# A change to a kernel

A Trainium2 kernel in Tile. Each change is traced through the code before it is run; then its result is given, and at the end why.

## The inputs

From the reference program:

~~~python
D_MODEL = 1024
BATCH = 1
SEQ = 2048
DEPTH = 1
GLA_WIDTH = D_MODEL // 2
DIFF_WIDTH = D_MODEL - GLA_WIDTH
GLA_HEADS = 4
GLA_DV = GLA_WIDTH // GLA_HEADS
GLA_DK = GLA_DV // 2
GLA_QK = GLA_HEADS * GLA_DK
GLA_GATE_RANK = 16
GLA_GATE_NORM = 16.0
GLA_CHUNK = 64
DIFF_HEADS = 4
DIFF_DV = DIFF_WIDTH // DIFF_HEADS
DIFF_DQK = DIFF_DV // 2
DIFF_QK = DIFF_HEADS * 2 * DIFF_DQK
Q_BLOCK = 128
ROPE_THETA = 10000.0
D_FF = 4 * D_MODEL
EPS = 1e-6
N_ADA = 6
PROJ_SIZES = (GLA_QK, GLA_QK, GLA_WIDTH, GLA_GATE_RANK, GLA_WIDTH, DIFF_QK, DIFF_QK, DIFF_WIDTH)
PROJ_WIDTH = sum(PROJ_SIZES)
kernel_name = "hybrid_gla_diffattn_parallel_block"
_drawn_inputs = setup_inputs
def setup_inputs(seed: int = 0) -> dict:
    key = jax.random.key(seed)
    ks = jax.random.split(key, 24)
    f32 = jnp.float32
    def nrm(k, shape, scale):
        return jax.random.normal(k, shape, f32) * scale
    def gain(k, shape):
        return 1.0 + 0.02 * jax.random.normal(k, shape, f32)
    offsets = jax.random.randint(ks[2], (BATCH, 1), 0, 1024, dtype=jnp.int32)
    positions = offsets + jnp.arange(SEQ, dtype=jnp.int32)[None, :]
    return {
        "x": nrm(ks[0], (BATCH, SEQ, D_MODEL), 1.0),
        "c": nrm(ks[1], (BATCH, D_MODEL), 1.0),
        "positions": positions,
        "ada_w": nrm(ks[3], (DEPTH, D_MODEL, N_ADA * D_MODEL), D_MODEL ** -0.5),
        "ada_b": nrm(ks[4], (DEPTH, N_ADA * D_MODEL), 0.02),
        "pre_norm_mix": gain(ks[5], (DEPTH, D_MODEL)),
        "post_norm_mix": gain(ks[6], (DEPTH, D_MODEL)),
        "w_in": nrm(ks[7], (DEPTH, D_MODEL, PROJ_WIDTH), D_MODEL ** -0.5),
        "gla_gate_w": nrm(ks[8], (DEPTH, GLA_GATE_RANK, GLA_QK), GLA_GATE_RANK ** -0.5),
        "gla_gate_b": nrm(ks[9], (DEPTH, GLA_QK), 0.1),
        "gla_norm": gain(ks[10], (DEPTH, GLA_DV)),
        "lambda_q1": nrm(ks[11], (DEPTH, DIFF_DQK), 0.1),
        "lambda_k1": nrm(ks[12], (DEPTH, DIFF_DQK), 0.1),
        "lambda_q2": nrm(ks[13], (DEPTH, DIFF_DQK), 0.1),
        "lambda_k2": nrm(ks[14], (DEPTH, DIFF_DQK), 0.1),
        "diff_norm": gain(ks[15], (DEPTH, DIFF_DV)),
        "w_out": nrm(ks[16], (DEPTH, D_MODEL, D_MODEL), D_MODEL ** -0.5),
        "pre_norm_mlp": gain(ks[17], (DEPTH, D_MODEL)),
        "post_norm_mlp": gain(ks[18], (DEPTH, D_MODEL)),
        "w_up": nrm(ks[19], (DEPTH, D_MODEL, D_FF), D_MODEL ** -0.5),
        "w_down": nrm(ks[20], (DEPTH, D_FF, D_MODEL), D_FF ** -0.5),
    }
def setup_inputs(seed=0):
    import zlib
    import numpy as np
    out = dict(_drawn_inputs(seed))
    spreads = {}
    factors = {'pre_norm_mix': 3.6,
     'post_norm_mix': 4.775,
     'gla_norm': 6.727,
     'lambda_k1': 4.77,
     'lambda_q2': 5.39,
     'lambda_k2': 7.916,
     'diff_norm': 8.0,
     'pre_norm_mlp': 5.91,
     'post_norm_mlp': 6.343}
    for name, (base, spread) in spreads.items():
        noise = np.random.default_rng([zlib.crc32(name.encode()), seed]).standard_normal(out[name].shape)
        drawn = base * np.exp(spread * noise) if base else spread * noise
        out[name] = __import__('jax').numpy.asarray(drawn.astype(out[name].dtype))
    for name, factor in factors.items():
        out[name] = (out[name] * factor).astype(out[name].dtype)
    return out
~~~

## The kernel

This version passes the check below. Parts that the changes do not touch are left out, as marked.

~~~python
import math
from contextlib import ExitStack
import concourse.bass as bass
import concourse.tile as tile
from concourse import mybir
from concourse.masks import make_identity
from concourse._compat import with_exitstack
F32 = mybir.dt.float32
F32R = mybir.dt.float32r
BF16 = mybir.dt.bfloat16
I32 = mybir.dt.int32
AF = mybir.ActivationFunctionType
ALU = mybir.AluOpType
AX = mybir.AxisListType
PSUM = bass.MemoryType.PSUM
DRAM = bass.MemoryType.DRAM
P = 128
S = 2048
D = 1024
NK = D // P
NH = 4
DFF = 4096
EPS = 1e-6
NT = S // 512
NTOK = S // P
LAM_INIT = 0.8 - 0.6 * math.exp(-0.3 * 0)
GNORM = 16.0
NEG = -3.0e38
HALVES = (64, 32, 16, 8, 4, 2, 1)
MIN_DECAY = 1.0e-17
# ... lines 31 to 33 left out
WL = 2
RA = 1.0
RB = 1.0
RC = 0.75
# ... lines 38 to 41 left out
MAGIC = 12582912.0
PI_LO = 3.1415925
@with_exitstack
def tile_hybrid_block(
    ctx, tc, x, c, pos, inv_freq, ada_w, ada_b, pre_mix, post_mix, w_in, w_lr,
    gate_w, gate_b, gla_norm, lams, diff_norm, w_out, pre_mlp, post_mlp, w_up, w_down, out,
):
    nc = tc.nc
    dram = ctx.enter_context(tc.tile_pool(name="dram", bufs=1, space=DRAM))
    const = ctx.enter_context(tc.tile_pool(name="const", bufs=1))
    kS = [dram.tile([4, P, S], F32, name=f"kS{h}") for h in range(2)]
    qS = [dram.tile([4, P, S], F32, name=f"qS{h}") for h in range(2)]
    vS = [dram.tile([P, NTOK, 2, P], F32, name=f"vS{q}") for q in range(2)]
    ropeS = [dram.tile([2, P, 512], F32, name=f"ropeS{t}") for t in range(NT)]
    gvS = [dram.tile([P, 4, 512], F32, name=f"gvS{t}") for t in range(NT)]
    sogS = [dram.tile([P, NH, 512], F32, name=f"sogS{t}") for t in range(NT)]
    mixS = [dram.tile([P, 4, 2 * NH, 2, P], F32, name=f"mixS{t}") for t in range(NT)]
    gtS = [dram.tile([1, D], F32, name=f"gtS{i}") for i in range(2)]
    xnS = [dram.tile([P, D], F32, name=f"xnS{i}") for i in range(NTOK)]
    x1S = [dram.tile([P, D], F32, name=f"x1S{i}") for i in range(NTOK)]
    ident = const.tile([P, P], F32, name="ident")
    make_identity(nc, ident)
    ones = const.tile([P, P], F32, name="ones")
    nc.vector.memset(ones, 1.0)
    tri = const.tile([P, P], F32, name="tri")
    nc.gpsimd.memset(tri, 1.0)
    nc.gpsimd.affine_select(out=tri, in_=tri, pattern=[[1, P]], compare_op=ALU.is_ge, fill=0.0,
                            base=0, channel_multiplier=-1)
    cst = const.tile([P, 4], F32, name="cst")
# ... lines 71 to 75 left out
    ccol = const.tile([P, NK], F32, name="ccol")
    nc.sync.dma_start(ccol, c)
    cols = const.tile([P, 48], F32, name="cols")
    prem = const.tile([P, 2, NK], F32, name="prem")
    postm = const.tile([P, 2, NK], F32, name="postm")
    gnc = const.tile([P, 2], F32, name="gnc")
    gbc = const.tile([P, 2], F32, name="gbc")
    ivf = const.tile([P, 1], F32, name="ivf")
    gw2 = const.tile([32, 2, P], F32, name="gw2")
    lamt = const.tile([P, 4, 64], F32, name="lamt")
    def load_consts():
        nc.sync.dma_start(cols, ada_b)
        nc.sync.dma_start(prem[:, 0, :], pre_mix)
        nc.sync.dma_start(prem[:, 1, :], pre_mlp)
        nc.sync.dma_start(postm[:, 0, :], post_mix)
        nc.sync.dma_start(postm[:, 1, :], post_mlp)
        nc.sync.dma_start(gnc[:, 0:1], gla_norm)
        nc.sync.dma_start(gnc[:, 1:2], diff_norm)
        nc.sync.dma_start(gbc, gate_b)
        nc.sync.dma_start(ivf, inv_freq)
        nc.sync.dma_start(gw2[0:16], gate_w)
        nc.sync.dma_start(gw2[16:32], gate_w)
        nc.sync.dma_start(lamt, lams.partition_broadcast(P))
    neglam = const.tile([P, 1], F32, name="neglam")
    ebt = const.tile([P, NT, 2, 4], F32, name="ebt")
    def rsqrt_col(pool, ss, n, inv_n, tag):
        y = pool.tile([P, n], F32, tag=tag + "y", name=tag + "y", bufs=2)
        nc.scalar.activation(y, ss, AF.Ln, scale=inv_n, bias=eps_c)
        nc.scalar.activation(y, y, AF.Exp, scale=-0.5)
        v = pool.tile([P, n], F32, tag=tag + "v", name=tag + "v", bufs=2)
        nc.vector.tensor_scalar(v, ss, inv_n, EPS, op0=ALU.mult, op1=ALU.add)
        w = pool.tile([P, n], F32, tag=tag + "w", name=tag + "w", bufs=2)
        nc.vector.tensor_tensor(w, y, y, op=ALU.mult)
        nc.vector.scalar_tensor_tensor(w, w, -0.5, v, op0=ALU.mult, op1=ALU.mult)
        r = pool.tile([P, n], F32, tag=tag + "r", name=tag + "r", bufs=2)
        nc.vector.scalar_tensor_tensor(r, w, 1.5, y, op0=ALU.add, op1=ALU.mult)
        return r
    def load_norm(src, xp, slots, on_act=False):
        xts = []
        ss = xp.tile([P, 4], F32, tag="nss", name="nss", bufs=2)
        for i in range(4):
            xt = xp.tile([P, D], F32, tag=slots[i][0], name="nx", bufs=slots[i][1])
            nc.sync.dma_start(xt, src[i])
            junk = xp.tile([P, D], BF16, tag="njunk", name="njunk", bufs=1)
            nc.scalar.activation(junk, xt, AF.Square, accum_out=ss[:, i:i + 1])
            xts.append(xt)
        r = rsqrt_col(xp, ss, 4, 1.0 / D, "nr")
        for i in range(4):
            if on_act:
                nc.scalar.activation(xts[i], xts[i], AF.Copy, scale=r[:, i:i + 1])
            else:
                nc.vector.tensor_scalar(xts[i], xts[i], r[:, i:i + 1], None, op0=ALU.mult)
        return xts
    def modulate(xts, a1, sh, hi, lo, tp, ttag, tb, pp, ptags):
        for k in range(NK):
            ps = pp.tile([P, 512], F32, tag=ptags[k % len(ptags)], name="ntr", bufs=2)
            for i in range(4):
                nc.tensor.transpose(ps[:, i * P:(i + 1) * P], xts[i][:, k * P:(k + 1) * P], ident)
            hf = tp.tile([P, 512], F32, tag=ttag, name="nhf", bufs=tb)
            nc.scalar.activation(hf, ps, AF.Identity, bias=sh[:, k:k + 1], scale=a1[:, k:k + 1])
            nc.vector.tensor_copy(hi[:, k, :], hf)
            eng = nc.gpsimd if k % 2 else nc.vector
            eng.tensor_tensor(lo[:, k, :], hf, hi[:, k, :].bitcast(F32), op=ALU.subtract)
    finished = set()
    def attention(tlist, sb, pw, pb, pp, tags, kb_, vb_, lag):
        steps = [(t, h, j) for t in tlist for h in range(NH) for j in range(4)]
        heads, qts, tiles, outs, rsd = {}, {}, {}, {}, {}
        dmask = sb.tile([P, 512], F32, tag="dmask", name="dmask", bufs=1)
        nc.gpsimd.memset(dmask, 0.0)
        nc.gpsimd.affine_select(out=dmask[:, 384:512], in_=dmask[:, 384:512], pattern=[[-1, P]],
                                compare_op=ALU.is_ge, fill=NEG, base=0, channel_multiplier=1)
        def rot_rows(src, h, n0, n):
            v = src[h // 2].rearrange("g (r m e) s -> (g r) m e s", m=2, e=2)
            return v[:, :, h % 2, n0:n0 + n]
        def load(step):
            t, h, j = step
            if (t, h) not in heads:
                Kc, Vc = [], []
                for ci in range(t + 1):
                    kt = sb.tile([P, 2, 512], F32R, tag="K", name="K", bufs=kb_)
                    nc.sync.dma_start(kt.bitcast(F32), rot_rows(kS, h, ci * 512, 512))
                    vt = sb.tile([P, 4, P], F32, tag="V", name="V", bufs=vb_)
# ... lines 158 to 161 left out
            if (t, h, j // 2) not in qts:
                q0 = 512 * t + 256 * (j // 2)
                qt = sb.tile([P, 2, 2, 256], F32R, tag="q", name="q", bufs=2)
# ... lines 165 to 169 left out
        def qk(step, ci):
            t, h, j = step
            Ps, nms, sums = tiles[step]
            Kc, qt = heads[t, h][0], qts[t, h, j // 2]
            qs = slice((j % 2) * P, (j % 2 + 1) * P)
            wd = 512 if ci < t else P * (j + 1)
            for m in range(2):
                ps = pp.tile([P, 512], F32, tag=tags["S"][0], name="S", bufs=tags["S"][1])
# ... lines 178 to 180 left out
                dst, nm = Ps[m][:, 512 * ci:512 * ci + wd], nms[m]
                init = None if ci == 0 else nm[:, ci - 1:ci]
                if ci < t:
                    nc.vector.tensor_scalar(dst, ps[:, :wd], -1.0, init, op0=ALU.mult, op1=ALU.min,
                                            accum_out=nm[:, ci:ci + 1])
                else:
                    nc.vector.tensor_tensor_reduce(out=dst, in0=ps[:, :wd], in1=dmask[:, 512 - wd:512],
                                                   op0=ALU.add, op1=ALU.min, scale=-1.0,
                                                   scalar=(3.0e38 if init is None else init),
                                                   accum_out=nm[:, ci:ci + 1])
        def softmax(step):
# ... lines 192 to 198 left out
            cf = sb.tile([P, 1], F32, tag="cf", name="cf", bufs=4)
# ... lines 200 to 202 left out
            if (t, h) not in rsd:
                rsd[t, h] = sb.tile([P, 4], F32, tag="rsd", name="rsd", bufs=3)
            nc.vector.tensor_copy(rsd[t, h][:, j:j + 1], sums[:, 1, 0:1])
        def pv(step, g):
            t, h, j = step
            pd, Vc = tiles[step][0][0], heads[t, h][1]
            if (t, h) not in outs:
                outs[t, h] = pp.tile([P, 4, P], F32, tag=tags["O"][0], name="O", bufs=tags["O"][1])
            nb = 4 * t + j + 1
            kbs = range(4 * g, min(4 * g + 4, nb))
            tp = pp.tile([P, 4, P], F32, tag=tags["T"][0], name="PT", bufs=tags["T"][1])
            for kb in kbs:
                nc.tensor.transpose(tp[:, kb % 4, :], pd[:, kb * P:(kb + 1) * P], ident)
            pt = sb.tile([P, 4, P], F32, tag="PTs", name="PTs", bufs=3)
# ... lines 217 to 220 left out
        def finish(t, h):
            finished.add((t, h))
            ops, rs1 = outs.pop((t, h)), rsd.pop((t, h))
            ss = sb.tile([P, 4], F32, tag="dss", name="dss", bufs=2)
            for j in range(4):
                junk = sb.tile([P, P], BF16, tag="djunk", name="djunk", bufs=1)
# ... lines 227 to 229 left out
            on = sb.tile([P, 4, P], F32, tag="don", name="don", bufs=1)
            nc.vector.tensor_tensor(on, ops, rr.unsqueeze(2).broadcast_to([P, 4, P]), op=ALU.mult)
            gps = pp.tile([P, 4, P], F32, tag=tags["T"][0], name="dps", bufs=tags["T"][1])
            for j in range(4):
                nc.tensor.transpose(gps[:, j, :], on[:, j, :], ident)
            mo = sb.tile([P, 4, 2, P], F32R, tag="dmo", name="dmo", bufs=1)
# ... lines 236 to 240 left out
        for s in range(n + lag):
            cur = steps[s] if s < n else None
            old = steps[s - lag] if s >= lag else None
            if cur is not None:
                for a in range(3):
                    load(steps[min(s + a, n - 1)])
                tiles[cur] = ([sb.tile([P, pw], F32, tag="P", name="P", bufs=pb) for _ in range(2)],
                              [sb.tile([P, 4], F32, tag="nm", name="nm", bufs=8) for _ in range(2)],
                              sb.tile([P, 2, 2], F32, tag="sums", name="sums", bufs=4))
# ... lines 250 to 263 left out
    c0 = ExitStack()
    cG = ExitStack()
    sb = c0.enter_context(tc.tile_pool(name="p0", bufs=2, side="left"))
    sg = cG.enter_context(tc.tile_pool(name="p0g", bufs=2, side="right"))
    cps = ExitStack()
    pp = cps.enter_context(tc.tile_pool(name="p0ps", bufs=1, space=PSUM))
    def ps_proj(name):
        return pp.tile([P, 512], F32, tag="A", name=name, bufs=2)
    def tA(name, dt=F32, shape=(P, 512)):
        return sb.tile(list(shape), dt, tag="tA", name=name, bufs=8)
    nc.scalar.preload_act_table_set("natural_log_exp_and_others")
    ca = const.tile([P, NK], F32, name="ca")
    nc.scalar.activation(ca, ccol, AF.Exp, scale=-1.0)
    nc.vector.tensor_scalar(ca, ca, 1.0, None, op0=ALU.add)
    nc.vector.reciprocal(ca, ca)
    nc.vector.tensor_tensor(ca, ca, ccol, op=ALU.mult)
    def rope_tables():
        angs = []
        for t in range(NT):
            pi = tA("posi", I32)
            nc.sync.dma_start(pi, pos[:, t * 512:(t + 1) * 512].partition_broadcast(P))
            ang = sg.tile([P, 512], F32, tag="nx", name="ang", bufs=4)
            nc.vector.tensor_copy(ang, pi)
            nc.vector.tensor_scalar(ang, ang, ivf, None, op0=ALU.mult)
            nn = tA("nn")
            nc.vector.tensor_scalar(nn, ang, 1.0 / (2 * math.pi), MAGIC, op0=ALU.mult, op1=ALU.add)
            nc.vector.tensor_scalar(nn, nn, -MAGIC, None, op0=ALU.add)
            for cc in (TWO_PI_1, TWO_PI_2, TWO_PI_3):
                nc.vector.scalar_tensor_tensor(ang, nn, -cc, ang, op0=ALU.mult, op1=ALU.add)
            nc.vector.tensor_scalar(ang, ang, PI_LO, -PI_LO, op0=ALU.min, op1=ALU.max)
            angs.append(ang)
            yield
        for t in range(NT):
            sn = sb.tile([P, 512], F32, tag="sinT", name="sn", bufs=2)
            tc.keep_in_program_order(nc.scalar.activation(sn, angs[t], AF.Sin))
            cn = sb.tile([P, 512], F32, tag="cosT", name="cn", bufs=2)
            tc.keep_in_program_order(nc.scalar.activation(cn, angs[t], AF.Abs))
            tc.keep_in_program_order(nc.scalar.activation(cn, cn, AF.Sin, scale=-1.0, bias=hpi_c))
            nc.gpsimd.dma_start(ropeS[t][0], cn)
            nc.gpsimd.dma_start(ropeS[t][1], sn)
        tc.keep_in_program_order(nc.scalar.preload_act_table_set("natural_log_exp_and_others"))
    def ada_chunk(j, acc=None):
        if acc is None:
            acc = sb.tile([P, D], F32, tag="adacc", name="adacc", bufs=1)
        for k in range(NK):
            raw = sb.tile([P, D], F32, tag="wraw", name="adaraw", bufs=3)
            nc.sync.dma_start(raw, ada_w[k * P:(k + 1) * P, j * D:(j + 1) * D])
            if k == 0:
                nc.vector.tensor_scalar(acc, raw, ca[:, 0:1], None, op0=ALU.mult)
            else:
                nc.vector.scalar_tensor_tensor(acc, raw, ca[:, k:k + 1], acc, op0=ALU.mult, op1=ALU.add)
            yield
        return acc
    def ada_cols(j, acc=None):
        acc = yield from ada_chunk(j, acc)
        ps = ps_proj("adaps")
        for b in range(NK):
            nc.tensor.matmul(ps[:, b:b + 1], acc[:, b * P:(b + 1) * P], ones[:, 0:1], start=True, stop=True)
        nc.vector.tensor_tensor(cols[:, j * NK:(j + 1) * NK], cols[:, j * NK:(j + 1) * NK], ps[:, 0:NK], op=ALU.add)
    def ada_gate(j, g):
        yield from ada_cols(j)
        gc = tA("gcol", F32, (P, NK))
        nc.vector.tensor_tensor(gc, cols[:, j * NK:(j + 1) * NK], postm[:, g, :], op=ALU.mult)
        yield
        ps = ps_proj("gtps")
        nc.tensor.transpose(ps[0:NK, 0:P], gc, ident)
        gr = tA("grow", F32, (NK, P))
        nc.vector.tensor_copy(gr, ps[0:NK, 0:P])
        nc.gpsimd.dma_start(gtS[g].rearrange("o (k p) -> (o k) p", p=P), gr)
    def make_a1(i, j):
        nc.vector.scalar_tensor_tensor(prem[:, i, :], cols[:, j * NK:(j + 1) * NK], 1.0, prem[:, i, :],
                                       op0=ALU.add, op1=ALU.mult)
    def ada_rest():
        yield from ada_gate(2, 0)
        yield from ada_cols(4)
        yield from ada_cols(3)
        make_a1(1, 4)
        yield from ada_gate(5, 1)
    def run(g, n=None):
        while n is None or n > 0:
            if next(g, run) is run:
                return False
            n = None if n is None else n - 1
        return True
    hT = {}
    NX = ([("nx", 4)] * 4, [("gin", 2), ("gin", 2), ("onm", 1), ("mo", 1)])
    def load_x(t):
        return load_norm([x[t * 512 + i * P:t * 512 + (i + 1) * P, :] for i in range(4)], sg, NX[t % 2], t == 0)
    def norm_in(t, xts=None, ptags="C"):
        hi = sb.tile([P, NK, 512], F32R, tag="hThi", name="hThi", bufs=2)
        lo = sb.tile([P, NK, 512], F32R, tag="hTlo", name="hTlo", bufs=2)
        xts = xts or load_x(t)
        modulate(xts, prem[:, 0, :], cols[:, 0:NK], hi, lo, sb, "tA", 8, pp, ptags)
        hT[t] = (hi, lo)
    def split_w(p, pool, nb, eng=nc.vector):
        whi, wlo = [], []
        for hf in range(2):
            raw = pool.tile([P, 4, 256], F32, tag="wraw", name="wraw", bufs=nb)
            nc.sync.dma_start(raw, w_in[p, :, 4 * hf:4 * hf + 4, :])
            wh = pool.tile([P, 4, 256], F32R, tag="whi", name="whi", bufs=nb)
            wl = pool.tile([P, 4, 256], F32R, tag="wlo", name="wlo", bufs=nb)
            nc.scalar.copy(wh, raw)
            eng.tensor_tensor(wl, raw, wh.bitcast(F32), op=ALU.subtract)
            whi += [wh[:, k, :] for k in range(4)]
            wlo += [wl[:, k, :] for k in range(4)]
        return whi, wlo
    sc_a = ada_cols(1)
    run(sc_a, 3)
    load_consts()
    run(sc_a)
    make_a1(0, 1)
    sh_a = ada_cols(0, sb.tile([P, 4, 256], F32, tag="whi", name="adacc", bufs=3).rearrange("p a b -> p (a b)"))
    run(sh_a, 3)
    xts = load_x(0)
    run(sh_a)
    norm_in(0, xts, "CBDCBDCB")
    def gla_consts(pool, lraw):
        nc.sync.dma_start(lraw, w_lr)
        lw1 = pool.tile([P, NK, 32], F32R, tag="lw1", name="lw1", bufs=1)
        lw2 = pool.tile([P, NK, 32], F32R, tag="lw2", name="lw2", bufs=1)
        nc.vector.memset(lw2.bitcast(F32), 0.0)
        nc.vector.tensor_copy(lw1[:, :, 0:16], lraw)
        nc.vector.tensor_copy(lw2[:, :, 0:16], lraw)
        nc.vector.tensor_tensor(lw1[:, :, 16:32], lraw, lw1[:, :, 0:16].bitcast(F32), op=ALU.subtract)
        rst = pool.tile([P, 512], F32, tag="rst", name="rst", bufs=1)
        nc.vector.memset(rst, 1.0)
        nc.vector.memset(rst.rearrange("p (c n) -> p c n", n=P)[:, :, 0:1], 0.0)
        states = []
        for i in range(2):
            st = pool.tile([P, 2, 2, P], F32, tag=f"state{i}", name=f"state{i}", bufs=1)
            nc.vector.memset(st, 0.0)
            states.append(st)
        return lw1, lw2, rst, states
    glac = gla_consts(sg, sb.tile([P, NK, 16], F32, tag="wraw", name="lraw", bufs=3))
    lam_p = tA("lam_p", F32, (P, 2, 64))
    nc.vector.tensor_tensor(lam_p[:, 0, :], lamt[:, 0, :], lamt[:, 1, :], op=ALU.mult)
    nc.vector.tensor_tensor(lam_p[:, 1, :], lamt[:, 2, :], lamt[:, 3, :], op=ALU.mult)
    lam_s = sb.tile([P, 2], F32, tag="lam_s", name="lam_s", bufs=1)
    nc.vector.tensor_reduce(lam_s, lam_p, axis=AX.X, op=ALU.add)
    nc.scalar.activation(lam_s, lam_s, AF.Exp)
    nc.vector.tensor_tensor(neglam, lam_s[:, 1:2], lam_s[:, 0:1], op=ALU.subtract)
    nc.vector.tensor_scalar(neglam, neglam, -LAM_INIT, None, op0=ALU.add)
    nc.vector.tensor_scalar(gnc[:, 1:2], gnc[:, 1:2], 1.0 - LAM_INIT, None, op0=ALU.mult)
    rest, rope = ada_rest(), rope_tables()
    def load_w(p):
        if p != 2 and p != 3:
            run(rest, 2)
        return split_w(p, sb, 3)
    def proj_t(w, cb, t):
        ps = ps_proj("projt")
        whi, wlo = w
        hi, lo = hT[t]
        cs = slice(cb * P, (cb + 1) * P)
        for k in range(NK):
            nc.tensor.matmul(ps, whi[k][:, cs], hi[:, k, :], start=(k == 0), stop=False)
            nc.tensor.matmul(ps, whi[k][:, cs], lo[:, k, :], start=False, stop=False)
            nc.tensor.matmul(ps, wlo[k][:, cs], hi[:, k, :], start=False, stop=(k == NK - 1))
        return ps
    def proj_n(w, t, i2):
        ps = ps_proj("projn")
        whi, wlo = w
        hi, lo = hT[t]
        for i in range(2):
            o = ps[:, i * 256:(i + 1) * 256]
            tk = slice((2 * i2 + i) * P, (2 * i2 + i + 1) * P)
            for k in range(NK):
                nc.tensor.matmul(o, hi[:, k, tk], whi[k], start=(k == 0), stop=False)
                nc.tensor.matmul(o, hi[:, k, tk], wlo[k], start=False, stop=False)
                nc.tensor.matmul(o, lo[:, k, tk], whi[k], start=False, stop=(k == NK - 1))
        return ps
    def gate_scan(t, consts, pool, ta):
        hi, lo = hT[t]
        lw1, lw2, rst = consts[0:3]
        ps = ps_proj("lrps")
        for k in range(NK):
            nc.tensor.matmul(ps[0:32, :], lw1[:, k, :], hi[:, k, :], start=(k == 0), stop=False)
            nc.tensor.matmul(ps[0:32, :], lw2[:, k, :], lo[:, k, :], start=False, stop=(k == NK - 1))
        lrT = pool.tile([32, 512], F32, tag="lrT", name="lrT", bufs=1)
        nc.vector.tensor_copy(lrT, ps[0:32, :])
        for j in range(2):
            zp = ps_proj("zps")
            nc.tensor.matmul(zp, gw2[:, j, :], lrT, start=True, stop=True)
            za, zm, b16 = ta("za"), ta("zm"), ta("b16")
            nc.scalar.activation(za, zp, AF.Abs, bias=gbc[:, j:j + 1])
            nc.vector.tensor_scalar(zm, zp, gbc[:, j:j + 1], 0.0, op0=ALU.add, op1=ALU.min)
            nc.scalar.activation(za, za, AF.Exp, scale=-1.0)
            nc.scalar.activation(za, za, AF.Ln, bias=one_c)
            nc.vector.tensor_tensor(zm, zm, za, op=ALU.subtract)
            nc.vector.tensor_tensor_scan(b16, rst, zm, 0.0, op0=ALU.mult, op1=ALU.add)
            yield j, b16
    E, Ei = {}, {}
    def gates(t):
        for j, b16 in gate_scan(t, glac, sg, tA):
            nc.vector.tensor_scalar(b16, b16, MIN_LOG16, None, op0=ALU.max)
            e1 = sg.tile([P, 512], F32, tag="qd", name="qd", bufs=4)
            e2 = sg.tile([P, 512], F32, tag="kd", name="kd", bufs=4)
            nc.scalar.activation(e1, b16, AF.Exp, scale=1.0 / GNORM)
            nc.scalar.activation(e2, b16, AF.Exp, scale=-1.0 / GNORM)
            nc.vector.tensor_copy(ebt[:, t, j, :], e1.rearrange("p (c n) -> p c n", n=P)[:, :, P - 1])
            E[t, j], Ei[t, j] = e1, e2
    def gla_proj(ts2):
        for q in range(2):
            w = load_w(2 + q)
            run(rope, 1)
            for t in ts2:
                if q == 0 and t % 2:
                    norm_in(t)
                    gates(t)
                for i2 in range(2):
                    ps = proj_n(w, t, i2)
                    ev = tA("gvev", F32, (P, 2, 256))
                    nc.scalar.copy(ev.rearrange("p a b -> p (a b)"), ps)
                    nc.gpsimd.dma_start(gvS[t][:, 2 * i2:2 * i2 + 2, 256 * q:256 * q + 256], ev)
        for q in range(2):
            w = load_w(4 + q)
            run(rope, 1)
            for j in range(2):
                for t in ts2:
                    ps = proj_t(w, j, t)
                    ev = tA("ogev")
                    nc.scalar.activation(ev, ps, AF.Exp, scale=-1.0)
                    nc.scalar.activation(ev, ev, AF.Ln, bias=one_c)
                    nc.scalar.activation(ev, ev, AF.Exp, scale=-1.0)
                    nc.vector.tensor_tensor(ev, ps, ev, op=ALU.mult)
                    nc.gpsimd.dma_start(sogS[t][:, 2 * q + j, :], ev)
        run(rope)
        w = load_w(0)
        for j in range(2):
# ... lines 492 to 499 left out
    def gla_in(ck, pool, nb):
        t, ci = ck // 4, ck % 4
        gin = pool.tile([P, 2, 512], F32, tag="gin", name="gin", bufs=nb)
        gv, sog = gin[:, 0, :], gin[:, 1, :].rearrange("p (h n) -> p h n", h=NH)
        nc.sync.dma_start(gv, gvS[t][:, ci, :])
        nc.sync.dma_start(sog, sogS[t][:, :, ci * P:(ci + 1) * P])
        return gv, sog
    def gla_mix(qd, kdT, AT, gv, state, tag):
        ops = pp.tile([P, NH, P], F32, tag=tag, name="ops", bufs=2)
        for j in range(2):
            for hh in range(2):
                nc.tensor.matmul(ops[:, 2 * j + hh, :], qd[j], state[:, j, hh, :], start=True, stop=False)
                nc.tensor.matmul(ops[:, 2 * j + hh, :], AT[:, j, hh, :],
                                 gv[:, (2 * j + hh) * P:(2 * j + hh + 1) * P], start=False, stop=True)
        ups = pp.tile([P, 2, 2, P], F32, tag="C", name="ups", bufs=2)
        for j in range(2):
            nc.tensor.matmul(ups[:, j, :, :], kdT[:, j * P:(j + 1) * P], gv[:, 256 * j:256 * j + 256],
                             start=True, stop=True)
        return ops, ups
    def gla_norm_out(ops, pool):
        ss = pool.tile([P, NH], F32, tag="gss", name="gss", bufs=2)
        for h in range(NH):
            junk = pool.tile([P, P], BF16, tag="gjunk", name="gjunk", bufs=1)
            nc.scalar.activation(junk, ops[:, h, :], AF.Square, accum_out=ss[:, h:h + 1])
        rr = rsqrt_col(pool, ss, NH, 1.0 / P, "gr")
        onm = pool.tile([P, 2, NH, P], F32, tag="onm", name="onm", bufs=1)
        on = onm[:, 0, :, :]
        nc.vector.tensor_tensor(on, ops, rr.unsqueeze(2).broadcast_to([P, NH, P]), op=ALU.mult)
        return onm
    def gla_store(ck, onm, sog, pool):
        on, mf = onm[:, 0, :, :], onm[:, 1, :, :]
        gps = pp.tile([P, NH, P], F32, tag="C", name="gps", bufs=2)
        for h in range(NH):
            nc.tensor.transpose(gps[:, h, :], on[:, h, :], ident)
        nc.vector.scalar_tensor_tensor(mf, gps, gnc[:, 0:1], sog, op0=ALU.mult, op1=ALU.mult)
        mo = pool.tile([P, NH, 2, P], F32R, tag="mo", name="mo", bufs=1)
        nc.vector.tensor_copy(mo[:, :, 0, :], mf)
        nc.vector.tensor_tensor(mo[:, :, 1, :], mf, mo[:, :, 0, :].bitcast(F32), op=ALU.subtract)
        nc.gpsimd.dma_start(mixS[ck // 4][:, ck % 4, 0:NH, :, :], mo.bitcast(F32))
    def gla(ts2):
        states = glac[3]
        for ck in range(4 * ts2[0], 4 * ts2[0] + 8):
# ... lines 542 to 544 left out
            tps = pp.tile([P, 256], F32, tag="C", name="tps", bufs=2)
            for j in range(2):
                nc.tensor.transpose(tps[:, j * P:(j + 1) * P], Ei[t, j][:, cs], ident)
            kdT = sg.tile([P, 256], F32, tag="kdT", name="kdT", bufs=2)
            nc.scalar.copy(kdT, tps)
            AT = sg.tile([P, 2, 2, P], F32, tag="AT", name="AT", bufs=2)
            for hh in range(2):
                sps = pp.tile([P, 2, P], F32, tag="B", name="sps", bufs=2)
# ... lines 553 to 568 left out
    def gla_any(tq, gn, gcon, masks):
        def ta(name):
            return gn.tile([P, 512], F32, tag=name, name=name, bufs=2)
        hi = gn.tile([P, NK, 512], F32R, name="hThi")
        lo = gn.tile([P, NK, 512], F32R, name="hTlo")
        xts = load_norm([x[tq * 512 + i * P:tq * 512 + (i + 1) * P, :] for i in range(4)], gn, [("nx", 4)] * 4)
        modulate(xts, prem[:, 0, :], cols[:, 0:NK], hi, lo, gn, "nhf", 2, pp, "C")
        hT[tq] = (hi, lo)
        b16s = [b for _, b in gate_scan(tq, gcon, gn, ta)]
        qr, kr = [], []
        for p, dst, sc in ((0, qr, 0.125), (1, kr, 1.0)):
            w = split_w(p, gn, 2)
            for j in range(2):
                d = gn.tile([P, 512], F32, tag=f"raw{p}{j}", name="raw")
# ... lines 583 to 585 left out
        for ck in range(4 * tq, 4 * tq + 4):
            cs = slice((ck % 4) * P, (ck % 4 + 1) * P)
            gv, sog = gla_in(ck, gn, 1)
            AT = gn.tile([P, 2, 2, P], F32, tag="AT", name="AT")
            kdT = gn.tile([P, 256], F32, tag="kdT", name="kdT")
            tps = pp.tile([P, 256], F32, tag="C", name="tps", bufs=2)
            qd, eb = [], []
            for j in range(2):
                b = b16s[j][:, cs]
                def scores(qq, kk, mask, first):
                    for hh in range(2):
                        r = slice(64 * hh, 64 * hh + 64)
                        sps = pp.tile([P, P], F32, tag="B", name="sps", bufs=2)
                        nc.tensor.matmul(sps, kk[r], qq[r], start=True, stop=True)
                        if first:
                            nc.vector.tensor_tensor(AT[:, j, hh, :], sps, mask, op=ALU.mult)
                        else:
                            tm = gn.tile([P, P], F32, tag="tm", name="tm", bufs=2)
                            nc.vector.tensor_tensor(tm, sps, mask, op=ALU.mult)
                            nc.vector.tensor_tensor(AT[:, j, hh, :], AT[:, j, hh, :], tm, op=ALU.add)
                scores(qr[j][:, cs], kr[j][:, cs], ident, True)
                for i, h in enumerate(HALVES):
                    e = gn.tile([P, P // (2 * h), 2 * h], F32, tag="e", name="e", bufs=2)
# ... lines 609 to 614 left out
                    qe = gn.tile([P, P], F32, tag="qe", name="qe", bufs=2)
                    ke = gn.tile([P, P], F32, tag="ke", name="ke", bufs=2)
# ... lines 617 to 619 left out
                d = gn.tile([P, P], F32, tag="e", name="d", bufs=2)
# ... lines 621 to 624 left out
                q_ = gn.tile([P, P], F32, tag=f"qdec{j}", name="qdec")
                nc.scalar.activation(q_, b, AF.Exp, scale=1.0 / GNORM)
                b_ = gn.tile([P, 1], F32, tag=f"ebc{j}", name="ebc")
# ... lines 628 to 636 left out
            for hh in range(2):
                r = slice(64 * hh, 64 * hh + 64)
                nc.vector.tensor_tensor(ns[r, :, hh, :], ns[r, :, hh, :], ups[r, :, hh, :], op=ALU.add)
            gla_store(ck, gla_norm_out(ops, gn), sog, gn)
    def diff_proj(ts2):
        cosT, sinT = {}, {}
        for t in ts2:
            cosT[t] = sb.tile([P, 512], F32, tag="cosT", name="cosT", bufs=2)
            sinT[t] = sb.tile([P, 512], F32, tag="sinT", name="sinT", bufs=2)
            nc.sync.dma_start(cosT[t], ropeS[t][0])
            nc.sync.dma_start(sinT[t], ropeS[t][1])
        for p in range(4):
            w = load_w(6 + p)
            dst = qS if p < 2 else kS
            scale = 0.125 if p < 2 else 1.0
            for t in ts2:
                fab = []
                for cb in range(2):
                    ps = proj_t(w, cb, t)
                    f = tA("rf")
                    nc.scalar.activation(f, ps, AF.Copy, scale=scale)
                    fab.append(f)
                    if cb == 0:
                        yield
                fa, fb = fab
                r1, r2, r3 = tA("r1"), tA("r2"), tA("r3")
                nc.gpsimd.tensor_tensor(r2, fb, sinT[t], op=ALU.mult)
                nc.gpsimd.tensor_tensor(r3, fb, cosT[t], op=ALU.mult)
                nc.vector.tensor_tensor(r1, fa, cosT[t], op=ALU.mult)
                nc.vector.tensor_tensor(r1, r1, r2, op=ALU.subtract)
                nc.vector.tensor_tensor(fa, fa, sinT[t], op=ALU.mult)
                nc.vector.tensor_tensor(fb, fa, r3, op=ALU.add)
                for g, src in ((0, r1), (1, fb)):
                    hi = sb.tile([P, 512], F32R, tag="rhi", name="rhi", bufs=2)
                    lo = sb.tile([P, 512], F32R, tag="rlo", name="rlo", bufs=2)
                    nc.vector.tensor_copy(hi, src)
                    nc.vector.tensor_tensor(lo, src, hi.bitcast(F32), op=ALU.subtract)
                    tk = slice(t * 512, (t + 1) * 512)
                    nc.gpsimd.dma_start(dst[p % 2][g, :, tk], hi.bitcast(F32))
                    nc.gpsimd.dma_start(dst[p % 2][2 + g, :, tk], lo.bitcast(F32))
                yield
        for q in range(2):
            w = load_w(10 + q)
            for t in ts2:
                for i2 in range(2):
                    ps = proj_n(w, t, i2)
                    ev = tA("vev", F32, (P, 2, 256))
                    nc.scalar.copy(ev.rearrange("p a b -> p (a b)"), ps)
                    b0 = 4 * t + 2 * i2
                    nc.gpsimd.dma_start(vS[q][:, b0:b0 + 2, :, :], ev.rearrange("p a (e d) -> p a e d", e=2))
                    yield
    gates(0)
    gla_proj((0, 1))
    dp, ga = diff_proj((0, 1)), gla((0, 1))
    for i in range(22):
        run(ga, 1 + (i + GA0 >= 22))
        run(dp, 1)
    norm_in(2)
    run(dp, 1)
    gates(2)
    run(dp)
    run(ga)
    gla_proj((2, 3))
    dp, ga = diff_proj((2, 3)), gla((2, 3))
    while run(ga, GA1):
        run(dp, 1)
    cG.close()
    fm = const.tile([P, 1], F32, name="fm")
    nc.vector.tensor_reduce(fm, ebt.rearrange("p a b c -> p (a b c)"), axis=AX.X, op=ALU.min)
    nc.vector.tensor_scalar(fm, fm, MIN_DECAY, None, op0=ALU.is_lt)
    fps = pp.tile([P, 512], F32, tag="A", name="fps", bufs=2)
    nc.tensor.matmul(fps[0:1, 0:1], fm, ones[:, 0:1], start=True, stop=True)
    fi = const.tile([1, 1], I32, name="fi")
    nc.vector.tensor_copy(fi, fps[0:1, 0:1])
    cA = ExitStack()
    sa = cA.enter_context(tc.tile_pool(name="pA0", bufs=2, side="right", reuse_waits="tile"))
    atags = {"S": ("B", 2), "O": ("D", 2), "T": ("C", 2)}
    at = attention((0, 1), sa, 1024, 6, pp, atags, 3, 3, 2)
    while run(dp, 1):
        run(at, AT0)
    run(rest)
    c0.close()
    with tc.tile_pool(name="gc", bufs=1, side="left", reuse_waits="tile") as gc:
        flag = nc.values_load(fi[0:1, 0:1], min_val=0, max_val=P)
        with tc.If(flag > 0):
            gcon = gla_consts(gc, gc.tile([P, NK, 16], F32, name="lraw"))
            masks = gc.tile([P, len(HALVES), P], F32, name="masks")
            nc.vector.memset(masks, 1.0)
            for i, h in enumerate(HALVES):
                mv = masks[:, i, :].rearrange("p (a c) -> p a c", c=2 * h)
                nc.vector.memset(mv[:, :, 0:h], 0.0)
                nc.gpsimd.affine_select(out=mv, in_=mv, pattern=[[-2 * h, P // (2 * h)], [0, 2 * h]],
                                        compare_op=ALU.is_ge, fill=0.0, base=0, channel_multiplier=1)
                nc.gpsimd.affine_select(out=mv, in_=mv, pattern=[[2 * h, P // (2 * h)], [0, 2 * h]],
                                        compare_op=ALU.is_ge, fill=0.0, base=h - 1, channel_multiplier=-1)
            for t in range(NT):
                gla_any(t, gc, gcon, masks)
    c1 = ExitStack()
    sw = c1.enter_context(tc.tile_pool(name="p1w", bufs=2, side="left", reuse_waits="tile"))
    gtg = sw.tile([P, D], F32, tag="gtg", name="gtg", bufs=1)
    nc.gpsimd.dma_start(gtg, gtS[0].partition_broadcast(P))
    wohi, wolo = [], []
    for k in range(NK):
        run(at, WL)
        raw = sw.tile([P, D], F32, tag="wx", name="woraw", bufs=3)
        nc.gpsimd.dma_start(raw, w_out[k * P:(k + 1) * P, :])
        wh = sw.tile([P, D], F32R, tag=f"wohi{k}", name="wohi", bufs=1)
        wl = sw.tile([P, D], F32R, tag=f"wolo{k}", name="wolo", bufs=1)
        nc.scalar.copy(wh, raw)
        nc.vector.tensor_tensor(wl, raw, wh.bitcast(F32), op=ALU.subtract)
        wohi.append(wh)
        wolo.append(wl)
    def out_proj(tiles):
        for tk in tiles:
            assert all((tk // 4, h) in finished for h in range(NH))
            mx = sw.tile([P, 2 * NH, 2, P], F32R, tag="mx", name="mx", bufs=2)
            for ks in (slice(0, 7), slice(7, 8)) if tk >= 12 else (slice(0, 8),):
                nc.sync.dma_start(mx[:, ks].bitcast(F32), mixS[tk // 4][:, tk % 4, ks])
            xt = sw.tile([P, D], F32, tag="wx", name="wxt", bufs=3)
            nc.sync.dma_start(xt, x[tk * P:(tk + 1) * P, :])
            yps = []
            ss = sw.tile([P, 2], F32, tag="wss", name="wss", bufs=2)
            for b in range(2):
                yp = pp.tile([P, 512], F32, tag=("B" if tk > 12 and tk % 2 else "A"), name="Y", bufs=2)
# ... lines 761 to 767 left out
                junk = sw.tile([P, 512], BF16, tag="wjunk", name="wjunk", bufs=1)
                nc.scalar.activation(junk, yp, AF.Square, accum_out=ss[:, b:b + 1])
                yps.append(yp)
            s1 = sw.tile([P, 1], F32, tag="ws1", name="ws1", bufs=2)
            nc.vector.tensor_tensor(s1, ss[:, 0:1], ss[:, 1:2], op=ALU.add)
            r = rsqrt_col(sw, s1, 1, 1.0 / D, "wr")
            yt = sw.tile([P, D], F32, tag="wx", name="wyt", bufs=3)
# ... lines 775 to 779 left out
            s2 = sw.tile([P, 1], F32, tag="ws2", name="ws2", bufs=2)
# ... lines 781 to 785 left out
    def interleave(at, first, rate, later):
        due, i = 0.0, 0
        while run(at, 1):
            due += rate if i < first else later
            while due >= 1.0:
                if len(wsteps) == 96 or not ready(len(wsteps) // 8):
                    due = 0.0
                    break
                run(op, 1)
                wsteps.append(1)
                due -= 1.0
            i += 1
    wsteps = []
    def ready(tk):
        return all((tk // 4, h) in finished for h in range(NH))
# ... lines 801 to 803 left out
    sa = cA.enter_context(tc.tile_pool(name="pA1", bufs=2, side="right", reuse_waits="tile"))
# ... lines 805 to 809 left out
    sh = c2.enter_context(tc.tile_pool(name="p2h", bufs=2, side="right", reuse_waits="tile"))
    FC = 2
    def norm_mid(half, pp, ptags):
        out_ = []
        for t in range(2):
            hi = sh.tile([P, NK, 512], F32R, tag=f"h2hi{t}", name="h2hi", bufs=1)
            lo = sh.tile([P, NK, 512], F32R, tag=f"h2lo{t}", name="h2lo", bufs=1)
            tk0 = 8 * half + 4 * t
            xts = []
            for i in range(4):
                xt = sh.tile([P, D], F32, tag="mraw", name="nx", bufs=4)
# ... lines 821 to 824 left out
        return out_
    def split(raw, hi, lo):
        nc.scalar.copy(hi, raw)
        nc.vector.tensor_tensor(lo, raw, hi.bitcast(F32), op=ALU.subtract)
    def up_w(ff):
        raw = sh.tile([P, NK, P], F32, tag="mraw", name="upraw", bufs=4)
        nc.sync.dma_start(raw, w_up[ff])
        whi = sh.tile([P, NK, P], F32R, tag="uphi", name="uphi", bufs=2)
        wlo = sh.tile([P, NK, P], F32R, tag="uplo", name="uplo", bufs=2)
        split(raw, whi, wlo)
        return whi, wlo
# ... lines 836 to 842 left out
    pp = c2.enter_context(tc.tile_pool(name="p2ps", bufs=1, space=PSUM, reuse_waits="tile"))
    sm = c2.enter_context(tc.tile_pool(name="p2m", bufs=2, side="left", reuse_waits="tile"))
    gtg = sm.tile([P, D], F32, tag="gtg", name="gtg", bufs=1)
    nc.sync.dma_start(gtg, gtS[1].partition_broadcast(P))
    def up(w):
        whi, wlo = w
        ut = []
        for t in range(2):
            ps = pp.tile([P, 512], F32, tag="up", name="up", bufs=2)
# ... lines 852 to 856 left out
            r = sh.tile([P, 512], F32, tag="nhf", name="relu", bufs=3)
            nc.scalar.activation(r, ps, AF.Relu)
            nc.vector.tensor_tensor(r, r, r, op=ALU.mult)
            uhi = sm.tile([P, 512], F32R, tag="uhi", name="uhi", bufs=6)
            ulo = sm.tile([P, 512], F32R, tag="ulo", name="ulo", bufs=6)
# ... lines 862 to 864 left out
    def down_w(ff):
        raw = sh.tile([P, D], F32, tag="mraw", name="dnraw", bufs=4)
        nc.sync.dma_start(raw, w_down[ff * P:(ff + 1) * P, :])
        dhi = sm.tile([P, D], F32R, tag="dnhi", name="dnhi", bufs=4)
        dlo = sm.tile([P, D], F32R, tag="dnlo", name="dnlo", bufs=4)
        split(raw, dhi, dlo)
        return dhi, dlo
    def load_x1(ti, half):
        xt = (sh if half else sm).tile([P, D], F32, tag="mraw" if half else "fx", name="x1t", bufs=4 if half else 2)
        nc.sync.dma_start(xt, x1S[ti])
        return xt
    def final(ti, ya, xts):
        half = ti // 8
        xt = xts.pop(ti) if ti in xts else load_x1(ti, half)
        ss = sm.tile([P, 2], F32, tag="fss", name="fss", bufs=2)
        for b in range(2):
            junk = sm.tile([P, 512], BF16, tag="fjunk", name="fjunk", bufs=1)
            nc.scalar.activation(junk, ya[:, 512 * b:512 * b + 512], AF.Square, accum_out=ss[:, b:b + 1])
        s1 = sm.tile([P, 1], F32, tag="fs1", name="fs1", bufs=2)
# ... lines 884 to 896 left out
    xts, downw = {}, {}
    for half in range(2):
        yacc = [sm.tile([P, D], F32, tag=f"yacc{i}", name="yacc", bufs=1) for i in range(8)]
        for fc in range(32 // FC):
# ... lines 901 to 913 left out
            for i in range(8):
                tk = slice((i % 4) * P, (i % 4) * P + P)
                for b in range(2):
                    cs = slice(512 * b, 512 * b + 512)
                    ps = pp.tile([P, 512], F32, tag="dn", name="dn", bufs=4)
# ... lines 919 to 931 left out
_INV_FREQ = [
# ... lines 933 to 955 left out
    def rot(a):
        return a.reshape(D, 2, 2, 2, 2, 32).transpose(0, 1, 4, 5, 3, 2).reshape(D, 512)
# ... lines 958 to 971 left out
_INS = ["x", "c", "pos", "inv_freq", "ada_w", "ada_b", "pre_mix", "post_mix", "w_in", "w_lr", "gate_w",
        "gate_b", "gla_norm", "lams", "diff_norm", "w_out", "pre_mlp", "post_mlp", "w_up", "w_down"]
_OUTS = [((2048, 1024), "float32")]
def kernel(**inputs):
# ... lines 976 to 983 left out
    for name in _INS:
        a = laid[name]
        arrays[f"in_{name}_dram"] = a
        args.append(nc.dram_tensor(f"in_{name}_dram", a.shape, _mybir.dt.from_np(a.dtype), kind="ExternalInput").ap())
    for i, (shape, dtype) in enumerate(_OUTS):
        dt = _mybir.dt.from_np(_np.dtype(dtype))
        args.append(nc.dram_tensor(f"out_{i}_dram", shape, dt, kind="ExternalOutput").ap())
# ... lines 991 to 996 left out
~~~

## The check

Each version is built for the chip and then run in the instruction-level simulator with its race detector on. The run must end, and the outputs must be finite and agree with the reference within bounds. A version can fail by a data race, a semaphore race, a deadlock, NaN or inf, wrong values, a read of memory that it has not written, or a refusal by the build. The simulator fills memory that was never written with NaN and refuses most reads of bytes that still belong to an earlier tile. Tile gives a tile its slot at its first write; tiles of one tag take their slots in the order in which the code first writes them, while other ready work may be reordered; a deadlock over slots is found when the kernel is built.

## Change 1, to the kernel above

~~~diff
--- before.py
+++ after.py
@@ -84,18 +84,18 @@
     gw2 = const.tile([32, 2, P], F32, name="gw2")
     lamt = const.tile([P, 4, 64], F32, name="lamt")
     def load_consts():
-        nc.sync.dma_start(cols, ada_b)
-        nc.sync.dma_start(prem[:, 0, :], pre_mix)
-        nc.sync.dma_start(prem[:, 1, :], pre_mlp)
-        nc.sync.dma_start(postm[:, 0, :], post_mix)
-        nc.sync.dma_start(postm[:, 1, :], post_mlp)
-        nc.sync.dma_start(gnc[:, 0:1], gla_norm)
-        nc.sync.dma_start(gnc[:, 1:2], diff_norm)
-        nc.sync.dma_start(gbc, gate_b)
-        nc.sync.dma_start(ivf, inv_freq)
-        nc.sync.dma_start(gw2[0:16], gate_w)
-        nc.sync.dma_start(gw2[16:32], gate_w)
-        nc.sync.dma_start(lamt, lams.partition_broadcast(P))
+        nc.gpsimd.dma_start(cols, ada_b)
+        nc.gpsimd.dma_start(prem[:, 0, :], pre_mix)
+        nc.gpsimd.dma_start(prem[:, 1, :], pre_mlp)
+        nc.gpsimd.dma_start(postm[:, 0, :], post_mix)
+        nc.gpsimd.dma_start(postm[:, 1, :], post_mlp)
+        nc.gpsimd.dma_start(gnc[:, 0:1], gla_norm)
+        nc.gpsimd.dma_start(gnc[:, 1:2], diff_norm)
+        nc.gpsimd.dma_start(gbc, gate_b)
+        nc.gpsimd.dma_start(ivf, inv_freq)
+        nc.gpsimd.dma_start(gw2[0:16], gate_w)
+        nc.gpsimd.dma_start(gw2[16:32], gate_w)
+        nc.gpsimd.dma_start(lamt, lams.partition_broadcast(P))
     neglam = const.tile([P, 1], F32, name="neglam")
     ebt = const.tile([P, NT, 2, 4], F32, name="ebt")
     def rsqrt_col(pool, ss, n, inv_n, tag):
@@ -126,8 +126,8 @@
             else:
                 nc.vector.tensor_scalar(xts[i], xts[i], r[:, i:i + 1], None, op0=ALU.mult)
         return xts
-    def modulate(xts, a1, sh, hi, lo, tp, ttag, tb, pp, ptags):
-        for k in range(NK):
+    def modulate(xts, a1, sh, hi, lo, tp, ttag, tb, pp, ptags, ks=range(NK)):
+        for k in ks:
             ps = pp.tile([P, 512], F32, tag=ptags[k % len(ptags)], name="ntr", bufs=2)
             for i in range(4):
                 nc.tensor.transpose(ps[:, i * P:(i + 1) * P], xts[i][:, k * P:(k + 1) * P], ident)
@@ -330,9 +330,26 @@
         gr = tA("grow", F32, (NK, P))
         nc.vector.tensor_copy(gr, ps[0:NK, 0:P])
         nc.gpsimd.dma_start(gtS[g].rearrange("o (k p) -> (o k) p", p=P), gr)
-    def make_a1(i, j):
-        nc.vector.scalar_tensor_tensor(prem[:, i, :], cols[:, j * NK:(j + 1) * NK], 1.0, prem[:, i, :],
+    def make_a1(i, j, c0=0, c1=NK):
+        nc.vector.scalar_tensor_tensor(prem[:, i, c0:c1], cols[:, j * NK + c0:j * NK + c1], 1.0, prem[:, i, c0:c1],
                                        op0=ALU.add, op1=ALU.mult)
+    def ada_half(j, hf):
+        acc = tA("adah")
+        for a in range(4):
+            raw = sb.tile([P, 2, 512], F32, tag="wraw", name="adaraw", bufs=3)
+            c0 = j * D + hf * 512
+            nc.sync.dma_start(raw, ada_w[2 * a * P:2 * (a + 1) * P, c0:c0 + 512].rearrange("(r p) n -> p r n", p=P))
+            for r in range(2):
+                k = 2 * a + r
+                if k == 0:
+                    nc.vector.tensor_scalar(acc, raw[:, r, :], ca[:, 0:1], None, op0=ALU.mult)
+                else:
+                    nc.vector.scalar_tensor_tensor(acc, raw[:, r, :], ca[:, k:k + 1], acc, op0=ALU.mult, op1=ALU.add)
+        ps = ps_proj("adaps")
+        for b in range(4):
+            nc.tensor.matmul(ps[:, b:b + 1], acc[:, b * P:(b + 1) * P], ones[:, 0:1], start=True, stop=True)
+        cs = slice(j * NK + 4 * hf, j * NK + 4 * hf + 4)
+        nc.vector.tensor_tensor(cols[:, cs], cols[:, cs], ps[:, 0:4], op=ALU.add)
     def ada_rest():
         yield from ada_gate(2, 0)
         yield from ada_cols(4)
@@ -352,9 +369,11 @@
     def norm_in(t, xts=None, ptags="C"):
         hi = sb.tile([P, NK, 512], F32R, tag="hThi", name="hThi", bufs=2)
         lo = sb.tile([P, NK, 512], F32R, tag="hTlo", name="hTlo", bufs=2)
+        hT[t] = (hi, lo)
         xts = xts or load_x(t)
-        modulate(xts, prem[:, 0, :], cols[:, 0:NK], hi, lo, sb, "tA", 8, pp, ptags)
-        hT[t] = (hi, lo)
+        for ks in (range(4), range(4, NK)):
+            modulate(xts, prem[:, 0, :], cols[:, 0:NK], hi, lo, sb, "tA", 8, pp, ptags, ks)
+            yield
     def split_w(p, pool, nb, eng=nc.vector):
         whi, wlo = [], []
         for hf in range(2):
@@ -367,16 +386,17 @@
             whi += [wh[:, k, :] for k in range(4)]
             wlo += [wl[:, k, :] for k in range(4)]
         return whi, wlo
-    sc_a = ada_cols(1)
-    run(sc_a, 3)
     load_consts()
-    run(sc_a)
-    make_a1(0, 1)
-    sh_a = ada_cols(0, sb.tile([P, 4, 256], F32, tag="whi", name="adacc", bufs=3).rearrange("p a b -> p (a b)"))
-    run(sh_a, 3)
+    ada_half(1, 0)
     xts = load_x(0)
-    run(sh_a)
-    norm_in(0, xts, "CBDCBDCB")
+    n0 = norm_in(0, xts, "CBDCBDCB")
+    ada_half(0, 0)
+    make_a1(0, 1, 0, 4)
+    run(n0, 1)
+    ada_half(1, 1)
+    ada_half(0, 1)
+    make_a1(0, 1, 4, NK)
+    run(n0)
     def gla_consts(pool, lraw):
         nc.sync.dma_start(lraw, w_lr)
         lw1 = pool.tile([P, NK, 32], F32R, tag="lw1", name="lw1", bufs=1)
@@ -467,7 +487,7 @@
             run(rope, 1)
             for t in ts2:
                 if q == 0 and t % 2:
-                    norm_in(t)
+                    run(norm_in(t))
                     gates(t)
                 for i2 in range(2):
                     ps = proj_n(w, t, i2)
@@ -691,7 +711,7 @@
     for i in range(22):
         run(ga, 1 + (i + GA0 >= 22))
         run(dp, 1)
-    norm_in(2)
+    run(norm_in(2))
     run(dp, 1)
     gates(2)
     run(dp)
~~~

### Trace

1. The diff, hunk by hunk:
 - `load_consts`: twelve loads into `cols`, `prem`, `postm`, `gnc`, `gbc`, `ivf`, `gw2`, `lamt` move from `nc.sync` to `nc.gpsimd`.
 - `modulate`: gains `ks=range(NK)` and loops over it.
 - `make_a1`: gains a column range `c0:c1`.
 - `ada_half(j, hf)`: new; uses tags "tA" (8 slots), "wraw" (3), PSUM "A" (2), and writes four columns of `cols`.
 - `norm_in`: becomes a generator with two yields; `hT[t]` is set before the work.
 - Startup: `ada_cols(1)`, `ada_cols(0, ...)` and the "whi" accumulator are replaced by four `ada_half` calls, two `make_a1` calls and two runs of `n0`.
 - `gla_proj` and the main sequence: `run(norm_in(t))`, `run(norm_in(2))`.

2. `load_consts` on gpsimd. The destinations are SBUF const tiles and the sources DRAM inputs. The Trainium skill's DMA page puts accumulate, cast and irregular copies on GpSimd and only the plain transpose on SP/ACT; none of the twelve is a transpose. The broadcast form already runs on that engine in `nc.gpsimd.dma_start(gtg, gtS[0].partition_broadcast(P))`. Could the queue change lose an order? Consumers include `cols[:, cs]` adds, `make_a1`, `gate_scan`, `rope_tables` and `lam_p`; all are traced after the call, so Tile records a read-after-write on each tile and waits for DMA completion. Queue order is not relied on. The sizes are small: `cols` is 128 x 48 fp32. The layouts of `ada_b` and the others are in left-out lines, so the descriptor count is not formed exactly. Even one descriptor per element gives 6144 for `cols`.

3. `ada_half(1, 0)`, first trip, a=0: `c0 = 1024`; the source is rows 0:256, columns 1024:1536, viewed "(r p) n -> p r n" with p=128, so `raw[p, r, :]` holds row 128r+p. The destination is [128, 2, 512], 4 KiB per partition, the same size as the older "wraw" tile [P, D]. On the SBUF side the partition is dim 0 and r is a step inside the row, which is legal. With r=0, k=0: `tensor_scalar(acc, raw[:, 0, :], ca[:, 0:1])` writes `acc` before anything reads it. With r=1, k=1: row 128+p pairs with `ca[:, 1]`, as the old `ada_w[k * P:(k + 1) * P, ...]` paired with `ca[:, k:k + 1]`.
 Middle trip a=2: rows 512:768, k=4,5. Last a=3: rows 768:1024, k=6,7. All eight blocks are accumulated once, in the old order. Each `raw` is freed after two vector reads; a=3 reuses the slot of a=0, whose readers do not depend on a=3. No slot cycle there.

4. Matmuls in `ada_half`: b=0..3, `acc[:, 0:128]` to `acc[:, 384:512]` against `ones[:, 0:1]`, output `ps[:, b:b+1]`. Do four `start=True` groups in one bank damage each other? The PSUM page says the start flag clears bits, not data, and each group is a single matmul that never accumulates afterwards. Columns 0..3 keep their values. `ps[:, 0:4]` is all that is read, and all four are written. The vector add takes one PSUM input and one SBUF input, which is legal.

5. Column bookkeeping. `ada_half(1,0)`: `cs = 8:12`. `ada_half(0,0)`: `c0=0`, `cs = 0:4`. `ada_half(1,1)`: `c0=1536`, `cs = 12:16`. `ada_half(0,1)`: `c0=512`, `cs = 4:8`. Every column of scale and shift gets its sum exactly once, on top of the loaded bias. The old path for block b of chunk j wrote `cols[:, j*8+b]` from columns j*1024+128b; the half version gives b=4hf+b', the same.

6. `make_a1(0, 1, 0, 4)`: reads `cols[:, 8:12]`, updates `prem[:, 0, 0:4]` in place. `make_a1(0, 1, 4, NK)`: reads `cols[:, 12:16]`, updates `prem[:, 0, 4:8]`. No column is multiplied twice. `make_a1(1, 4)` in `ada_rest` takes the defaults 0..8 and is unchanged.

7. Generator order for `n0`. Creating it executes nothing. `run(n0, 1)` calls next once: `hi`, `lo` and `hT[0]` are made, `xts` is the non-empty list passed in, and `modulate` does k=0..3, reading `sh[:, k]` = `cols[:, 0:4]` and `a1[:, 0:4]`; both were finished by `ada_half(0, 0)` and `make_a1(0, 1, 0, 4)` above. Does k=0..3 touch any column still raw? `bias=sh[:, k:k + 1], scale=a1[:, k:k + 1]` says no. `run(n0)` then resumes with k=4..7 after the second halves, yields, resumes to the end and returns False. So `hi[:, 0:8, :]` and `lo` are fully written before `gates(0)`, which is the first reader outside `modulate`.

8. Could `ada_half(1, 1)` overwrite columns that the first `modulate` still reads? It writes `cols[:, 12:16]`, and `ada_half(0, 1)` writes `cols[:, 4:8]`; the first pass reads `cols[:, 0:4]`. Even a whole-tile dependence only makes the later write wait for earlier activations, and those do not wait on it.

9. Slots of "tA" in code order: adah, adah, hf0..hf3, adah, adah, hf4..hf7: the ninth tile, hf4, reuses the first adah, whose matmuls are long traced. hf4 feeds its own copies only. PSUM: "A" is used by `ada_half`; k=0..7 use C,B,D,C,B,D,C,B with two slots each; each `ntr` is freed by its activation. The "nx" tiles stay live until k=7's transposes; `ang` tiles of the same tag come later, at `run(rope, 1)`, and the transposes need nothing from them.

10. Names. `c0` in `ada_half` and `make_a1` is local, so the outer `c0 = ExitStack()` still reaches `c0.close()`. Removed: the "whi" accumulator; "whi" is still made by `split_w` with [P, 4, 256] and 3 buffers. "adacc" is still made by `ada_cols` in `ada_rest`. Tag sizes and counts do not grow.

11. Other callers. A bare `norm_in(t)` would now do nothing and leave `hT[t]` missing. The printed ones are t=0 through `n0`, t=1 and 3 through `run(norm_in(t))` with `t % 2`, and t=2 through `run(norm_in(2))`. All four are drained before `gates(t)`. `gla_any` calls `modulate` without `ks` and gets all eight. Part of `gla_proj` and of `norm_mid` is left out; neither is judged.

12. Weighing. No fault was met. The riskiest access is the first-half `modulate` reading `prem` and `cols` while the second halves are still partial; it is closed by `make_a1(0, 1, 0, 4)` preceding `run(n0, 1)` and by the per-column `a1[:, k:k + 1]`. The forecast is that the build succeeds and the outputs match the reference.

Verdict before the run: it passes the check (chance of passing: 92 in 100).

### Result

The version passed the check.

## Why change 1 passed

A near version read memory that it had not written, or went out of bounds:

~~~text
RuntimeError: Attempt to read data for sbuf tensor cols_133 (id: 11) accessed memory that's uninitialized
~~~

From that version to this one:

~~~diff
--- before.py
+++ after.py
@@ -85,16 +85,16 @@
     lamt = const.tile([P, 4, 64], F32, name="lamt")
     def load_consts():
-        nc.sync.dma_start(cols, ada_b)
-        nc.sync.dma_start(prem[:, 0, :], pre_mix)
-        nc.sync.dma_start(prem[:, 1, :], pre_mlp)
-        nc.sync.dma_start(postm[:, 0, :], post_mix)
-        nc.sync.dma_start(postm[:, 1, :], post_mlp)
-        nc.sync.dma_start(gnc[:, 0:1], gla_norm)
-        nc.sync.dma_start(gnc[:, 1:2], diff_norm)
-        nc.sync.dma_start(gbc, gate_b)
-        nc.sync.dma_start(ivf, inv_freq)
-        nc.sync.dma_start(gw2[0:16], gate_w)
-        nc.sync.dma_start(gw2[16:32], gate_w)
-        nc.sync.dma_start(lamt, lams.partition_broadcast(P))
+        nc.gpsimd.dma_start(cols, ada_b)
+        nc.gpsimd.dma_start(prem[:, 0, :], pre_mix)
+        nc.gpsimd.dma_start(prem[:, 1, :], pre_mlp)
+        nc.gpsimd.dma_start(postm[:, 0, :], post_mix)
+        nc.gpsimd.dma_start(postm[:, 1, :], post_mlp)
+        nc.gpsimd.dma_start(gnc[:, 0:1], gla_norm)
+        nc.gpsimd.dma_start(gnc[:, 1:2], diff_norm)
+        nc.gpsimd.dma_start(gbc, gate_b)
+        nc.gpsimd.dma_start(ivf, inv_freq)
+        nc.gpsimd.dma_start(gw2[0:16], gate_w)
+        nc.gpsimd.dma_start(gw2[16:32], gate_w)
+        nc.gpsimd.dma_start(lamt, lams.partition_broadcast(P))
     neglam = const.tile([P, 1], F32, name="neglam")
     ebt = const.tile([P, NT, 2, 4], F32, name="ebt")
@@ -387,6 +387,6 @@
             wlo += [wl[:, k, :] for k in range(4)]
         return whi, wlo
+    load_consts()
     ada_half(1, 0)
-    load_consts()
     xts = load_x(0)
     n0 = norm_in(0, xts, "CBDCBDCB")
~~~

The rule comes from the code and from how Tile tracks dependences: of a tile's writes, a read waits only for those traced before it. `ada_half` is a plain function, so its last line, `nc.vector.tensor_tensor(cols[:, cs], cols[:, cs], ps[:, 0:4], op=ALU.add)`, is traced at the call. That add reads `cols`, whose first writer is `nc.gpsimd.dma_start(cols, ada_b)` inside `load_consts()`. This version calls `load_consts()` before `ada_half(1, 0)`, so the add waits for the load.

The near version calls `ada_half(1, 0)` first. Its add on `cols[:, 8:12]` then has no earlier writer, which agrees with the message that `cols_133` "accessed memory that's uninitialized". The message names the tensor, not the instruction, but in the lines shown that add is the only read of `cols` traced before the load. The later load would also have overwritten the sum (not run). The queue change from `nc.sync` to `nc.gpsimd` creates no order here.

The older kernel called `load_consts()` after `run(sc_a, 3)`, but three steps of the generator trace only loads of `ada_w` and accumulations. The add came in the following `run(sc_a)`, after the load.

On a chip. No chip run of this version is shown, and a pass in the simulator leaves that open.

The trace in hindsight. The forecast was right. Step 2 decided it: consumers of the loaded constants "are traced after the call", including "`cols[:, cs]` adds". That is true, though it did not quote the call order `load_consts()` then `ada_half(1, 0)`, and step 12 named the half-finished `modulate` as the riskiest place instead. Step 10 is slightly false: "`adacc` is still made by `ada_cols`"; the tile is made in `ada_chunk`, which `ada_cols` calls. Step 2 also misstates the DMA page, which sends plain copies as well as transposes to SP/ACT; only the transpose is barred from GpSimd, so the move is still legal. The recounted columns, slots and row blocks hold. Step 2 left the layouts in the omitted lines open, and step 11 did the same for parts of `gla_proj` and `norm_mid`; the pass settles these doubts for the simulator only.

To carry over. When a generator that was advanced in parts becomes a plain function, check that the load of every tile it reads, such as `cols`, is traced before the call, since the final add is now traced at once.
